# A change to a kernel

A Trainium2 kernel in Tile. Each change is traced through the code before it is run; then its result is given, and at the end why.

## The inputs

From the reference program:

~~~python
D_MODEL = 1024
BATCH = 1
SEQ = 128
DEPTH = 1
DEC_BATCH = 1
DEC_SEQ = 1024
PAST_LEN = 256
GRID_W = 64
N_HEADS_A = 4
HEAD_K = 128
HEAD_V = 128
D_A = N_HEADS_A * HEAD_V
CONV_K = 5
CHUNK = 64
N_GROUPS_B = 4
POOL_WINDOWS = (2, 4, 8, 16)
D_B = 512
GROUP_B = D_B // N_GROUPS_B
D_FF = 2816
N_MOD = 6
EPS = 1e-6
D_IN = 4 * D_A + 4 * N_HEADS_A + D_B + 2 * D_MODEL
kernel_name = "hybrid_deltanet_pool_diffusion_step"
_drawn_inputs = setup_inputs
def setup_inputs(seed: int = 0) -> dict:
    key = jax.random.key(seed)
    ks = jax.random.split(key, 24)
    f32 = jnp.float32
    def nrm(k, shape, scale):
        return jax.random.normal(k, shape, f32) * scale
    dt = jnp.exp(jax.random.uniform(ks[14], (DEPTH, 2, N_HEADS_A), f32, math.log(1e-3), math.log(1e-1)))
    return {
        'x_prompt': nrm(ks[0], (BATCH, SEQ, D_MODEL), 1.0),
        'x_sample': nrm(ks[1], (DEC_BATCH, DEC_SEQ, D_MODEL), 1.0),
        'state_delta': nrm(ks[2], (DEC_BATCH, DEPTH, 2, N_HEADS_A, HEAD_K, HEAD_V), HEAD_K ** -0.5),
        'c': nrm(ks[3], (DEC_BATCH, D_MODEL), 1.0),
        'c_ctx': nrm(ks[4], (D_MODEL,), 1.0),
        'w_mod': nrm(ks[5], (DEPTH, D_MODEL, N_MOD * D_MODEL), 0.5 * D_MODEL ** -0.5),
        'b_mod': nrm(ks[6], (DEPTH, N_MOD * D_MODEL), 0.01),
        'g_pre_mix': 1.0 + nrm(ks[7], (DEPTH, D_MODEL), 0.02),
        'g_post_mix': 1.0 + nrm(ks[8], (DEPTH, D_MODEL), 0.02),
        'g_pre_ffn': 1.0 + nrm(ks[9], (DEPTH, D_MODEL), 0.02),
        'g_post_ffn': 1.0 + nrm(ks[10], (DEPTH, D_MODEL), 0.02),
        'w_in': nrm(ks[11], (DEPTH, D_MODEL, D_IN), D_MODEL ** -0.5),
        'conv_w': nrm(ks[12], (DEPTH, CONV_K, 3 * D_A), CONV_K ** -0.5),
        'a_log': jnp.log(jax.random.uniform(ks[13], (DEPTH, 2, N_HEADS_A), f32, 1.0, 16.0)),
        'dt_bias': dt + jnp.log(-jnp.expm1(-dt)),
        'g_onorm': 1.0 + nrm(ks[15], (DEPTH, HEAD_V), 0.02),
        'w_a_proj': nrm(ks[16], (DEPTH, D_A, D_MODEL), D_A ** -0.5),
        'w_pool': nrm(ks[17], (DEPTH, N_GROUPS_B, GROUP_B, GROUP_B), GROUP_B ** -0.5),
        'pool_scale': 1.0 + nrm(ks[18], (DEPTH, D_B), 0.02),
        'w_b_proj': nrm(ks[19], (DEPTH, D_B, D_MODEL), D_B ** -0.5),
        'w_o': nrm(ks[20], (DEPTH, D_MODEL, D_MODEL), D_MODEL ** -0.5),
        'w_up': nrm(ks[21], (DEPTH, D_MODEL, 2 * D_FF), D_MODEL ** -0.5),
        'w_down': nrm(ks[22], (DEPTH, D_FF, D_MODEL), D_FF ** -0.5),
    }
def setup_inputs(seed=0):
    import zlib
    import numpy as np
    out = dict(_drawn_inputs(seed))
    spreads = {}
    factors = {'state_delta': 5.954,
     'b_mod': 2.935,
     'g_post_mix': 8.0,
     'g_pre_ffn': 22.248,
     'g_post_ffn': 32.565,
     'g_onorm': 37.376,
     'pool_scale': 25.844}
    for name, (base, spread) in spreads.items():
        noise = np.random.default_rng([zlib.crc32(name.encode()), seed]).standard_normal(out[name].shape)
        drawn = base * np.exp(spread * noise) if base else spread * noise
        out[name] = __import__('jax').numpy.asarray(drawn.astype(out[name].dtype))
    for name, factor in factors.items():
        out[name] = (out[name] * factor).astype(out[name].dtype)
    return out
~~~

## The kernel

This version passes the check below. Parts that the changes do not touch are left out, as marked.

~~~python
from collections import deque
from contextlib import ExitStack
import numpy as np
import concourse.bass as bass
import concourse.tile as tile
from concourse import mybir
from concourse._compat import with_exitstack
F32 = mybir.dt.float32
F32R = mybir.dt.float32r
AF = mybir.ActivationFunctionType
ALU = mybir.AluOpType
PSUM = bass.MemoryType.PSUM
DRAM = bass.MemoryType.DRAM
P = 128
# ... lines 15 to 18 left out
NT = T // P
CH = 384
# ... lines 21 to 66 left out
def hybrid_layer(ctx: ExitStack, tc: tile.TileContext, ins, outs, dbg=None):
    nc = tc.nc
    PE, DVE, ACT, POOL, SP = nc.tensor, nc.vector, nc.scalar, nc.gpsimd, nc.sync
# ... lines 70 to 96 left out
    def v3(ap, a, b, o=0):
        return ap[:, o:o + a * b].rearrange("p (a b) -> p a b", b=b)
    def bc_mid(ap, n):
        return ap.rearrange("p (o n) -> p o n", o=1).to_broadcast([ap.shape[0], n, ap.shape[1]])
    def bc_last(ap, n):
        return ap.rearrange("p (n o) -> p n o", o=1).to_broadcast([ap.shape[0], ap.shape[1], n])
# ... lines 103 to 105 left out
    lo_eng, w_dma = [DVE], [SP]
# ... lines 107 to 121 left out
    def w_split():
# ... lines 123 to 131 left out
        if n == P:
            v, t = (x[:, 0:w].rearrange("p (k n) -> p k n", k=8) for x, w in ((hi, 2 * P), (t, P)))
            ACT.activation(out=v[:, :, 0:16], in_=t, func=AF.Copy)
            lo_eng[0].tensor_tensor(out=v[:, :, 16:32], in0=t, in1=v[:, :, 0:16].bitcast(F32), op=ALU.subtract)
            wsplit[i] = (hi, lo)
            return
        ACT.activation(out=hi[:, 0:n], in_=t[:, 0:n], func=AF.Copy)
        lo_eng[0].tensor_tensor(out=lo[:, 0:n], in0=t[:, 0:n], in1=hi[:, 0:n].bitcast(F32), op=ALU.subtract)
# ... lines 140 to 152 left out
    def split(src, hi, lo, eng=DVE):
        ACT.activation(out=hi, in_=src, func=AF.Copy)
        eng.tensor_tensor(out=lo, in0=src, in1=hi.bitcast(F32), op=ALU.subtract)
    turn = [0]
    lo_alt = [DVE]
    def scaled(parts, src, hi, lo):
# ... lines 159 to 162 left out
        for a, b, scale, bias in parts:
            if odd:
                ACT.activation(out=t[:, a:b], in_=src[:, a:b], func=AF.Identity, scale=scale,
                               bias=bias if bias is not None else 0.0)
            elif bias is not None:
                DVE.tensor_scalar(out=t[:, a:b], in0=src[:, a:b], scalar1=scale, scalar2=bias, op0=ALU.mult, op1=ALU.add)
            else:
                DVE.tensor_scalar(out=t[:, a:b], in0=src[:, a:b], scalar1=scale, scalar2=None, op0=ALU.mult)
        def rest():
            ACT.activation(out=hi, in_=t, func=AF.Copy)
            eng = lo_alt[0] if odd else DVE
# ... lines 174 to 202 left out
    with tc.manual_schedule():
# ... lines 204 to 255 left out
        def wcol(src, off, nk, n=P):
            wq.append((src[:, :, off:off + n], (P, nk, n)))
# ... lines 258 to 298 left out
        pt = psd("cs")
        PE.transpose(pt[:, 0:16], csil, ident[0:16, 0:16])
        cT = const.tile([P, 8, 32], F32, name="cT")
        POOL.memset(cT, 0.0)
# ... lines 303 to 306 left out
        def vectors():
            pt = psd("vt")
            PE.transpose(pt[:, 0:nvec], vrow[0:nvec], ident[0:nvec, 0:nvec])
            ACT.copy(out=vcol, in_=pt[:, 0:nvec])
            PE.transpose(pt[:, P:P + 60], crw, ident[0:60, 0:60])
            ACT.copy(out=ccol, in_=pt[:, P:P + 60])
# ... lines 313 to 315 left out
        for t in pad:
            POOL.memset(t[:, 0:2], 0.0)
            POOL.memset(t[:, 130:132], 0.0)
            POOL.memset(t[:, 1156:1158], 0.0)
# ... lines 320 to 339 left out
        def mod_rows(v, part, g_name, slot_i):
# ... lines 341 to 343 left out
            for n in range(2):
                pm = psd("modr")
                PE.matmul(pm[0:2, :], cst[:, C_SEL:C_SEL + 2], part[:, n * 512:(n + 1) * 512], start=True, stop=True)
                cs = slice(n * 512, (n + 1) * 512)
                DVE.tensor_tensor(out=ga[:, cs], in0=pm[0:2, :], in1=ga[:, cs], op=ALU.add)
                DVE.tensor_tensor(out=ga[:, cs], in0=ga[:, cs], in1=gb[:, cs], op=ALU.mult)
# ... lines 350 to 415 left out
        def gemm(nk, act, evac, m=P, w=None, chunks=range(NCH)):
            hi, lo = w or w_get()
            for c in chunks:
                pt = psg()
                o = pt[0:m, 0:CH]
                for k in range(nk):
# ... lines 422 to 425 left out
                    PE.matmul(o, wl, a_hi, start=False, stop=(k == nk - 1))
# ... lines 427 to 436 left out
        def conv_task(dst, m):
# ... lines 438 to 440 left out
            def evac(c, o):
                if c == 0:
                    while old is not None and taps[old]:
                        bg.popleft()()
                    ACT.copy(out=pb[:, 2:130], in_=o[:, 0:128])
                    ACT.copy(out=pb[:, 132:388], in_=o[:, 128:384])
                else:
                    ACT.copy(out=pb[:, 4 + c * CH:4 + (c + 1) * CH], in_=o)
# ... lines 449 to 454 left out
            ACT.activation(out=dst[:, 0:n], in_=pb[:, 0:n], func=AF.Copy, scale=w[0])
# ... lines 456 to 499 left out
        def pool_ops(g, u):
# ... lines 501 to 510 left out
            for half in range(2):
                nr = GRID_H // 2
                a0 = T_CTX + half * nr * GRID_W
                va, vb = v3(t0, nr, LW), v3(t1, nr, LW)
                pads(va[:, :, 0:p], va[:, :, p + GRID_W:LW], out=va[:, :, p:p + GRID_W], in_=v3(u, nr, GRID_W, a0))
                yield
                yield from window_sum(va, vb, GRID_W, w, lambda t, a, b: t[:, :, a:b], v3(s, nr, GRID_W, a0))
            LH = GRID_H + w
            grid = v3(s, GRID_H, GRID_W, T_CTX)
            for half in range(2):
                ncol = GRID_W // 2
                va, vb = v3(t0, LH, ncol), v3(t1, LH, ncol)
                cs = slice(half * ncol, (half + 1) * ncol)
                if half == 0:
                    rc = slot(name="rc")
                    POOL.dma_start(out=rc[:, 0:T], in_=I["rc"][g:g + 1].to_broadcast([P, T]))
                pads(va[:, 0:p], va[:, p + GRID_H:LH], out=va[:, p:p + GRID_H, :], in_=grid[:, :, cs])
                yield
                yield from window_sum(va, vb, GRID_H, w, lambda t, a, b: t[:, a:b, :], grid[:, :, cs])
# ... lines 530 to 550 left out
        def u_task(g, early=None):
            u = slot(name="u")
            def evac(c, o):
                ACT.copy(out=u[:, c * CH:(c + 1) * CH], in_=o)
# ... lines 555 to 566 left out
        def ab_task():
            abt.append(slot(name="ab"))
            hl, _ = w_get()
            for c in range(NCH):
# ... lines 571 to 582 left out
                ACT.copy(out=abt[0][0:32, c * CH:(c + 1) * CH], in_=o)
        gcol = {}
        gc_d = dram.tile([72, P], F32, name="gc_d")
        def gate_prep(fill):
# ... lines 587 to 606 left out
            ACT.copy(out=ab, in_=both[:, 16:32])
# ... lines 608 to 610 left out
            DVE.tensor_tensor(out=w3(xa), in0=ab[:, 0:8, :], in1=bc_last(dtb, NT), op=ALU.add)
            ACT.activation(out=w3(beta), in_=ab[:, 8:16, :], func=AF.Sigmoid)
            DVE.scalar_tensor_tensor(out=ax, in0=xa, scalar=-1.0, in1=xa, op0=ALU.mult, op1=ALU.max)
            ACT.activation(out=e, in_=ax, func=AF.Exp, scale=-1.0)
# ... lines 615 to 627 left out
            DVE.tensor_tensor(out=w3(q), in0=w3(q), in1=bc_last(alg, NT), op=ALU.mult)
# ... lines 629 to 660 left out
        def decay(h, eng):
            D_next[h] = [slot(name="D") for _ in range(2)]
            for d in range(2):
                t = D_next[h][d]
                o = (d * 4 + h) * NT
                SP.dma_start(
                    out=v3(t, NT, P),
# ... lines 668 to 670 left out
            for d in range(2):
# ... lines 672 to 674 left out
                for c in range(0, NT, 3):
                    v = v3(t, 3, P, c * P)
                    eng.tensor_tensor(out=v, in0=v, in1=bc_last(gcol["gc"][:, o + c:o + c + 3], P), op=ALU.subtract)
# ... lines 678 to 683 left out
        def delta_head(h, fill, prev_final):
            def tk(t, c):
                o = tokpos(c * P)
                return t[:, o:o + P]
# ... lines 688 to 700 left out
            ssq = small([P, 16], "ssq", 2)
            kT = slot(name="kT")
            for c in range(NT):
                pt = psd("tr")
                PE.transpose(pt[:, 0:P], tk(kC, c), ident)
                PE.transpose(pt[:, 2 * P:3 * P], tk(qC, c), ident)
                DVE.tensor_copy(out=kT[:, c * P:(c + 1) * P], in_=pt[:, 0:P])
                j1 = small([P, P], "jk", 1)
                ACT.activation(out=j1, in_=pt[:, 0:P], func=AF.Square, accum_out=ssk[:, c:c + 1])
                j2 = small([P, P], "jk", 1)
                ACT.activation(out=j2, in_=pt[:, 2 * P:3 * P], func=AF.Square, accum_out=ssq[:, c:c + 1])
                fill(F_TR)
            ske = small([P, 16], "ske", 2)[:, 0:NT]
            sqe = small([P, 16], "sqe", 2)[:, 0:NT]
            rk = small([P, 16], "rk", 2)[:, 0:NT]
            DVE.tensor_scalar(out=ske, in0=ssk[:, 0:NT], scalar1=EPS, scalar2=None, op0=ALU.add)
            DVE.tensor_scalar(out=sqe, in0=ssq[:, 0:NT], scalar1=EPS, scalar2=None, op0=ALU.add)
            DVE.reciprocal(out=rk, in_=ske)
            bp, bn, bl = [], [], []
            for d in range(2):
                b1 = small([P, 16], f"bp{d}", 2)[:, 0:NT]
                b2 = small([P, 16], f"bn{d}", 2)[:, 0:NT]
                b3 = small([P, 16], f"bl{d}", 2)[:, 0:NT]
                DVE.tensor_tensor(out=b1, in0=gcs("beta", d), in1=rk, op=ALU.mult)
                DVE.tensor_scalar(out=b2, in0=b1, scalar1=-1.0, scalar2=None, op0=ALU.mult)
                DVE.tensor_tensor(out=b3, in0=b1, in1=gcs("edl", d), op=ALU.mult)
                bp.append(b1)
                bn.append(b2)
                bl.append(b3)
            W = [slot(name="W") for _ in range(2)]
            for c in range(NT):
                pt = psd("gk")
                PE.matmul(pt[:, 0:P], tk(kC, c), tk(kC, c), start=True, stop=True)
                PE.matmul(pt[:, P:2 * P], tk(kC, c), tk(qC, c), start=True, stop=True)
                fill(F_GK)
                cs = slice(c * P, (c + 1) * P)
                for d in range(2):
                    DVE.scalar_tensor_tensor(out=W[d][:, cs], in0=pt[:, 0:P], scalar=bn[d][:, c:c + 1],
                                             in1=IN[d][:, cs], op0=ALU.mult, op1=ALU.mult)
                for d in range(2):
                    DVE.tensor_tensor(out=IN[d][:, cs], in0=pt[:, P:2 * P], in1=IN[d][:, cs], op=ALU.mult)
            Wv = [v3(w, NT, P) for w in W]
            WD = slot(name="WD")
            WDv = WD[:, 0:2 * NT * 32].rearrange("p (d c s) -> p d c s", d=2, c=NT)
            for b in range(4):
                bs = slice(32 * b, 32 * b + 32)
                DVE.transpose(out=WDv[bs, 0], in_=Wv[0][bs, :, bs])
                ACT.copy(out=WDv[bs, 1], in_=Wv[1][bs, :, bs])
            for d in range(2):
                SP.dma_start(out=sw_d[d].rearrange("c b r s -> (b r) c s"), in_=WDv[:, d])
            WB, XB = slot(name="WB"), slot(name="XB")
            SP.dma_start(out=XB[0:72, 0:1024], in_=I["eye32"])
            SP.dma_start(out=WB[0:72, 0:1024], in_=sw_d.rearrange("d c b r s -> (d c b) (r s)"))
            nk = sqrt_cols(ske, NT, False)
            nq = sqrt_cols(sqe, NT, True)
            DVE.tensor_scalar(out=nq, in0=nq, scalar1=SCALE, scalar2=None, op0=ALU.mult)
            next(prev_final, None)
            fill(F_D1 * 0.4)
            pop(4)
            fill(F_D1 * 0.6)
            vT = slot(name="vT")
            wb = WB[0:72, 0:1024].rearrange("p (r s) -> p r s", s=32)
            xb = XB[0:72, 0:1024].rearrange("p (r c) -> p r c", c=32)
            tt = WD
            for s in range(31):
                n, m = 31 - s, s + 1
                o = tt[0:72, 0:n * m].rearrange("p (r c) -> p r c", c=m)
                DVE.tensor_tensor(out=o, in0=wb[:, s + 1:32, s:s + 1].to_broadcast([72, n, m]),
                                  in1=xb[:, s:s + 1, 0:m].to_broadcast([72, n, m]), op=ALU.mult)
                DVE.tensor_tensor(out=xb[:, s + 1:32, 0:m], in0=xb[:, s + 1:32, 0:m], in1=o, op=ALU.add)
                fill(F_SUB)
                if s == 8:
                    next(prev_final, None)
                    until(f"v{h}")
                    flush_bg()
                    silu_pending()
                    vC = qkvC.pop(h)[2]
                if s in (14, 16, 18):
                    c = 3 * (s // 2 - 7)
                    cs = slice(c * P, (c + 3) * P)
# ... lines 781 to 789 stand in the diff
            for d in range(2):
                POOL.memset(X[d][:, 0:T], 0.0)
            XT64 = slot(name="XT64")
            XT = v3(XT64, NT, 64)
            POOL.memset(XT64[:, 0:NT * 64], 0.0)
            XS = slot(name="XS")
            XDv = [v3(XS, NT, 32, d * NT * 32) for d in range(2)]
            XTbv, QTv = v3(XS, NT, 32, 2 * NT * 32), v3(XS, NT, 32, 3 * NT * 32)
            silu_pending(1)
            for d in range(2):
                SP.dma_start(out=XDv[d], in_=sx_d[d].rearrange("c b r s -> (b r) c s"))
            for b in range(4):
                bs = slice(32 * b, 32 * b + 32)
                SP.dma_start(out=Xv[1][bs, :, bs], in_=sx_d[1, :, b].rearrange("c r s -> r c s"))
            for b in range(2):
                bs = slice(32 * b, 32 * b + 32)
                SP.dma_start(out=XT[bs, :, bs], in_=sx_d[0, :, b].rearrange("c r s -> r c s"))
            pop(4)
            fill(F_D2)
            silu_pending(1)
            DVE.transpose(out=XTbv, in_=XDv[1])
            for b in range(4):
                bs = slice(32 * b, 32 * b + 32)
                DVE.transpose(out=Xv[0][bs, :, bs], in_=XDv[0][bs])
            for b in range(2):
                bs = slice(32 * b, 32 * b + 32)
                b2 = slice(64 + 32 * b, 96 + 32 * b)
                ACT.copy(out=XT[b2, :, bs], in_=XTbv[b2])
            fill(1000)
            l1a = psd("l1a")
            lv = v3(l1a, NT, 32)
            for c in range(NT):
                for p_, q_ in ((0, 1), (2, 3)):
                    pp, qq = slice(32 * p_, 32 * p_ + 32), slice(32 * q_, 32 * q_ + 32)
                    PE.matmul(lv[pp, c], Wv[1][qq, c, pp], XTbv[qq, c], start=True, stop=True,
                              tile_position=(32 * q_, 32 * p_))
                    PE.matmul(lv[qq, c], Wv[0][pp, c, qq], XDv[0][pp, c], start=True, stop=True,
                              tile_position=(32 * p_, 32 * q_))
                if c % 3 == 2:
                    fill(F_L1)
            DVE.tensor_copy(out=QTv, in_=lv)
            fill(F_M)
            l1b, l1c = psd("l1b"), psd("l1c")
            lb, lc = v3(l1b, NT, 32), v3(l1c, NT, 32)
            for c in range(NT):
                for p_, q_ in ((0, 1), (2, 3)):
                    pp, qq = slice(32 * p_, 32 * p_ + 32), slice(32 * q_, 32 * q_ + 32)
                    PE.matmul(lb[qq, c], QTv[pp, c], Xv[1][pp, c, pp], start=True, stop=True,
                              tile_position=(32 * p_, 32 * q_))
                    PE.matmul(lb[pp, c], QTv[qq, c], Xv[0][qq, c, qq], start=True, stop=True,
                              tile_position=(32 * q_, 32 * p_))
                PE.matmul(lc[64:96, c], Xv[1][64:96, c, 64:96], QTv[64:96, c], start=True, stop=True,
                          tile_position=(64, 64))
                PE.matmul(lc[32:64, c], Xv[0][32:64, c, 32:64], QTv[32:64, c], start=True, stop=True,
                          tile_position=(32, 32))
                if c % 3 == 2:
                    fill(F_L1)
            DVE.tensor_copy(out=XT[64:96, :, 32:64], in_=lc[64:96])
            ACT.copy(out=XT[32:64, :, 0:32], in_=lc[32:64])
            ACT.copy(out=Xv[1][32:64, :, 0:32], in_=lb[32:64])
            DVE.tensor_copy(out=Xv[0][64:96, :, 96:128], in_=lb[64:96])
            ACT.copy(out=Xv[1][96:128, :, 64:96], in_=lb[96:128])
            DVE.tensor_copy(out=Xv[0][0:32, :, 32:64], in_=lb[0:32])
            fill(F_M)
            lo_, hi_ = slice(0, 64), slice(64, 128)
            Q2v = v3(XT64, NT, 64, NT * 64)
            parts = ((0, 5), (5, 9))
            for c0, c1 in parts:
                l2 = v3(psd("l2a"), 8, 64)
                for c in range(c0, c1):
                    PE.matmul(l2[lo_, c - c0], Wv[1][hi_, c, lo_], XT[hi_, c], start=True, stop=True,
                              tile_position=(64, 0))
                    PE.matmul(l2[hi_, c - c0], Wv[0][lo_, c, hi_], XT[lo_, c], start=True, stop=True,
                              tile_position=(0, 64))
                    if c in (2, 6):
                        fill(F_L2)
                DVE.tensor_copy(out=Q2v[:, c0:c1], in_=l2[:, 0:c1 - c0])
                fill(F_M)
            for c0, c1 in parts:
                l2 = v3(psd("l2b"), 8, 64)
# ... lines 870 to 876 left out
                ACT.copy(out=Xv[1][hi_, c0:c1, lo_], in_=l2[hi_, 0:c1 - c0])
                DVE.tensor_copy(out=Xv[0][lo_, c0:c1, hi_], in_=l2[lo_, 0:c1 - c0])
                fill(F_M)
            if h == 0:
# ... lines 881 to 885 left out
                dump("vT", vT[:, 0:T])
                dump("kT", kT[:, 0:T])
                dump("nk", nk)
# ... lines 889 to 895 left out
            def late_o():
# ... lines 897 to 903 left out
                for d in range(2):
# ... lines 905 to 910 left out
                    else:
                        DVE.tensor_tensor(out=o, in0=half(p5, d), in1=o, op=ALU.add)
                        if part[d] is not None:
                            POOL.tensor_tensor(out=o, in0=o, in1=part[d], op=ALU.add)
# ... lines 915 to 922 left out
            def step(cf, cb):
# ... lines 924 to 926 left out
                if not first:
                    p1, p4 = psd("p1"), psd("p4")
                    for d in range(2):
                        PE.matmul(half(p1, d), tk(kC, cc[d]), S[d], start=True, stop=True)
                    for d in range(2):
                        c = cc[d]
                        r[d] = small([P, P], "rr", 3)
                        DVE.scalar_tensor_tensor(out=r[d], in0=half(p1, d), scalar=gcs("negc", d, c),
                                                 in1=vT[:, c * P:(c + 1) * P], op0=ALU.mult, op1=ALU.add)
                    for d in range(2):
                        PE.matmul(half(p4, d), tk(qC, cc[d]), S[d], start=True, stop=True)
                    fill(F_S1)
                else:
                    r = [vT[:, 0:P]] * 2
# ... lines 941 to 951 left out
                for d in range(2):
                    c = cc[d]
                    v1[d] = small([P, P], "v1", 4)
                    ACT.activation(out=v1[d], in_=half(p2, d), func=AF.Copy, scale=bp[d][:, c:c + 1])
                    if not first:
                        part[d] = small([P, P], "ou", 4)
                        ACT.activation(out=part[d], in_=half(p4, d), func=AF.Copy, scale=gcs("egc", d, c))
# ... lines 959 to 980 left out
            dk = decay(h + 1, POOL) if h + 1 < H else iter(())
# ... lines 982 to 989 left out
            def final():
# ... lines 991 to 996 left out
                if h < H - 1:
                    POOL.tensor_tensor(out=v3(oa, NT, P), in0=v3(oa, NT, P), in1=bc_last(ro, P), op=ALU.mult)
# ... lines 999 to 1002 left out
                for c in range(NCH):
                    pt = psd("oT")
                    if h == H - 1:
                        o3 = v3(oa, 3, P, c * CH)
                        DVE.tensor_tensor(out=o3, in0=o3, in1=bc_last(ro[:, 3 * c:3 * c + 3], P), op=ALU.mult)
# ... lines 1008 to 1012 left out
                    if h == H - 1:
                        cs = slice(c * CH, (c + 1) * CH)
                        split(ya[:, cs], ya_hi[h][:, cs], ya_lo[h][:, cs])
# ... lines 1016 to 1037 left out
        def pool_proj():
# ... lines 1039 to 1043 left out
            for g in GORD:
# ... lines 1045 to 1047 left out
                for c in range(NCH):
                    cs = slice(c * CH, (c + 1) * CH)
                    pt = psg()
                    wh, wl = hi[:, g * P:(g + 1) * P], lo[:, g * P:(g + 1) * P]
                    PE.matmul(pt[:, 0:CH], wh, dh[:, cs], start=True, stop=False)
                    PE.matmul(pt[:, 0:CH], wh, dl[:, cs], start=False, stop=False)
                    PE.matmul(pt[:, 0:CH], wl, dh[:, cs], start=False, stop=True)
                    scaled([(0, CH, vc("pool_scale", g), None)], pt[:, 0:CH], yh[:, cs], yl[:, cs])()
# ... lines 1056 to 1058 left out
        def yb_task(m):
            t = slot(name="sg")
            def evac(c, o):
                ACT.copy(out=t[:, c * CH:(c + 1) * CH], in_=o)
            yield from gemm(4, yb_at, evac)
            SP.dma_start(out=mb_d[m], in_=t[:, 0:T])
        def gb_task(m):
            t = slot(name="sg")
            POOL.dma_start(out=t[:, 0:T], in_=mb_d[m])
            def evac(c, o):
                cs = slice(c * CH, (c + 1) * CH)
                ACT.activation(out=o, in_=o, func=AF.Sigmoid)
                DVE.tensor_tensor(out=t[:, cs], in0=o, in1=t[:, cs], op=ALU.mult)
            yield from gemm(8, h_at, evac)
            POOL.dma_start(out=mb_d[m], in_=t[:, 0:T])
            dump(f"mb{m}", t[:, 0:T])
        def ga_task(m):
            s = slot(name="sga")
            def evac(c, o):
                ACT.activation(out=s[:, c * CH:(c + 1) * CH], in_=o, func=AF.Sigmoid)
            yield from gemm(8, h_at, evac)
            ACT.dma_start(out=sg_d[m], in_=s[:, 0:T])
        pre_t = {}
        def pre_load(m):
            if m < 8:
                pre_t[m] = slot(name="mbl"), slot(name="sgl")
                SP.dma_start(out=pre_t[m][0][:, 0:T], in_=mb_d[m])
                SP.dma_start(out=pre_t[m][1][:, 0:T], in_=sg_d[m])
        def pre_task(m):
            if m == 0:
                pre_load(0)
            pre_load(m + 1)
            mb, sg = pre_t[m]
            def evac(c, o):
                cs = slice(c * CH, (c + 1) * CH)
                t = small([P, CH], "sp", 4)
                DVE.tensor_tensor(out=t, in0=o, in1=sg[:, cs], op=ALU.mult)
                POOL.tensor_tensor(out=mb[:, cs], in0=t, in1=mb[:, cs], op=ALU.add)
            yield from gemm(3, ya_at, evac)
        MODS = [(v, n) for v in (2, 4, 3, 5) for n in range(2)]
        mod_q = deque()
        mod_i = [0]
        mod_part = []
        mod_late = []
        mod_buf = []
        def mod_ahead():
            tiles = mod_buf.pop() if mod_buf else [slot(name="wm") for _ in range(4)]
            mod_q.append(mod_load(*MODS[mod_i[0]], tiles))
            mod_i[0] += 1
        def mod_end():
            while mod_late:
                mod_late.pop()()
        def mod_step():
            v, n = MODS[mod_i[0] - len(mod_q)]
            if n == 0:
                mod_part.append(slot(name="part"))
            mod_buf.append(mod_q.popleft())
            mod_half(mod_part[0], n, mod_buf[-1])
            if n == 0:
                return
            part = mod_part.pop()
            def end():
                if v == 2:
                    mod_rows(2, part, "g_post_mix", 0)
                elif v == 4:
                    mod_cols(4, part, A2)
                    make_A(A2, "g_pre_ffn")
                elif v == 3:
                    mod_cols(3, part, B2)
                else:
                    mod_rows(5, part, "g_post_ffn", 1)
            mod_late.append(end)
        def with_mod(task, ahead=True):
            yield from task
            mod_end()
            mod_step()
            if ahead:
                mod_ahead()
            else:
                mod_buf.clear()
            yield 3000
        def mark(name):
            done.add(name)
            return
            yield
        done = set()
        def gemm_stream():
            mod_ahead()
            yield from u_task(GORD[0], early[0])
            yield from u_task(GORD[1], early[1])
            for g in GORD[2:]:
# ... lines 1150 to 1156 stand in the diff
            for m in range(8):
                yield from yb_task(m)
            yield from mark("yb")
            for h in range(H):
                yield from z_task(h)
                yield from mark(f"z{h}")
                for i, (kind, m) in enumerate(GATES[h]):
                    if i == N_FIRST and h + 1 < H:
                        yield from qkv_tasks(h + 1)
                    if m == 7 and kind == "a":
                        for k in range(H - 1):
                            ya_load(k)
                    yield from (ga_task if kind == "a" else gb_task)(m)
            flush_bg()
            for m in range(8):
                yield from pre_task(m)
            yield from mark("end")
        stream = gemm_stream()
        debt = [0.0]
        stopped = [None]
        def fill(ns):
            debt[0] += ns
            while debt[0] > 0 and "end" not in done:
                if stopped[0] in done:
                    debt[0] = 0.0
                    return
                x = next(stream, None)
                if x is None:
                    break
                debt[0] -= x
        def until(name):
            while name not in done:
                next(stream, None)
        early = []
        def norm_k(k, c, pt=None):
            if c == 0:
                h_hi.append(slot(F32R, "hh"))
                h_lo.append(slot(F32R, "hl"))
            norm_mod(pt or norm_T(xt[c], k), c, A1, B1, k, *h_at(k, c))
        def early_mm(k, c, tiles=slice(0, 2)):
            a_hi, a_lo = h_at(k, c)
            for (hi, lo), acc in early[tiles]:
                if c < len(acc):
                    wh, wl = hi[:, k * P:(k + 1) * P], lo[:, k * P:(k + 1) * P]
                    PE.matmul(acc[c], wh, a_hi, start=(k == 0), stop=False)
                    PE.matmul(acc[c], wh, a_lo, start=False, stop=False)
                    PE.matmul(acc[c], wl, a_hi, start=False, stop=(k == 7))
        units = [(k, c) for c in range(2) for k in range(2)] + [(k, c) for c in range(2) for k in range(2, 4)]
        units += [(k, 2) for k in range(4)] + [(k, c) for s in range(2, 4) for c in range(NCH) for k in (2 * s, 2 * s + 1)]
        lag = 3
        def early_step(i):
            norm_k(*units[i])
            if i >= lag:
                early_mm(*units[i - lag], slice(0, 1) if i - lag < 4 else slice(0, 2))
        vectors()
        run(x_norm(0))
        mods = [mod_slice(s) for s in range(4)]
        next(mods[0])
        first = [norm_T(xt[0], k) for k in range(2)]
        next(mods[0])
        early.append((w_get(), [psg()[:, 0:CH] for _ in range(3)]))
        for k in range(2):
            norm_k(k, 0, first[k])
        run(x_norm(1))
        next(mods[1])
        for i in (2, 3):
            early_step(i)
        next(mods[1])
        early.append((w_get(), [psd()[:, 0:CH] for _ in range(2)]))
        norm = x_norm(2)
        for i in range(4, 8):
            early_step(i)
            early_mm(*units[i - 4], slice(1, 2))
            next(norm)
        for i in range(8, len(units)):
            if i in (9, 14):
                next(mods[2 if i == 9 else 3])
            early_step(i)
            if i in (10, 15):
                next(mods[2 if i == 10 else 3])
# ... lines 1237 to 1243 stand in the diff
        gate_prep(fill)
        dk = decay(0, DVE)
        next(dk)
        flush_bg()
        for _ in range(3):
            silu_pending(1)
            fill(2500)
        for _ in dk:
            fill(1500)
        until("yb")
        bg_n[:] = 0, 0
        yb_hi = yb_lo = None
        w_dma[0] = ACT
        final = iter(())
        for h in range(H):
            if h:
                until(f"k{h}")
            flush_bg()
            silu_pending()
            final = delta_head(h, lambda ns, f=FH[h]: fill(ns * f), final)
            if h + 1 < H:
                until(f"z{h}")
        until("z3")
        next(final)
        lo_eng[0], w_dma[0] = DVE, SP
        sg_t = {}
        mh = [[None] * 3 for _ in range(NCH)]
        ml = [[None] * 3 for _ in range(NCH)]
        def merge(c, wa):
            ah, al = ya_at(H - 1, c)
            later = deque()
            for m in range(8):
                g = m // 3
                ks = slice((m % 3) * CH, (m % 3 + 1) * CH)
                ws = slice(m * P, (m + 1) * P)
                mb, sg = (x[:, c * CH:(c + 1) * CH] for x in pre_t[m])
                if m % 3 == 0:
                    mh[c][g], ml[c][g] = slot(F32R, "mh"), slot(F32R, "ml")
                o = (psd if c else psg)("pa")[:, 0:CH]
                PE.matmul(o, wa[0][:, ws], ah, start=True, stop=False)
                PE.matmul(o, wa[0][:, ws], al, start=False, stop=False)
                PE.matmul(o, wa[1][:, ws], ah, start=False, stop=True)
                DVE.tensor_tensor(out=sg, in0=o, in1=sg, op=ALU.mult)
                (DVE if c == 0 and m % 2 else POOL).tensor_tensor(out=mb, in0=sg, in1=mb, op=ALU.add)
                if c == NCH - 1:
                    del pre_t[m]
                later.append((mb, mh[c][g][:, ks], ml[c][g][:, ks]))
                if len(later) > 2:
                    split(*later.popleft())
                yield 490
            while later:
                split(*later.popleft())
                yield 490
        war = slot(name="wr")
        SP.dma_start(out=war[:, 0:D], in_=w_a[:, 3])
        fill(F_E1)
        wa = slot(F32R, "wah"), slot(F32R, "wal")
        split(war[:, 0:D], wa[0][:, 0:D], wa[1][:, 0:D])
        next(final, None)
        flush_bg()
        for m, _ in enumerate(merge(0, wa)):
            fill(F_E3)
            if m == 3:
                until("end")
        G1 = []
        for cond in range(2):
            s = slot(name="G1")
            SP.dma_start(out=s[:, 0:D], in_=grow_d[cond:cond + 1, :].to_broadcast([P, D]))
            G1.append(s)
        og_t, xr_t = {}, {}
        kept = {}
        def o_gemm(c, tail=None):
            for half in range(2):
                acc = [psg("o") if half == 0 else psd("o") for _ in range(3)]
                for i4 in range(4):
                    n, kp = O_ORD[c][4 * half + i4]
                    whi, wlo = kept.pop((n, kp), None) or w_get()
                    if half and i4 > 1 and c < NCH - 1:
                        kept[n, kp] = whi, wlo
                    if tail:
# ... lines 1324 to 1352 left out
        def modulate(pt, c, k, out):
            turn[0] += 1
            for a, b, cond in [(0, P, 0), (P, CH, 1)] if c == 0 else [(0, CH, 1)]:
                A, B = A2[:, cond, k:k + 1], B2[:, cond, k:k + 1]
                if c == 1 or turn[0] % 2:
                    ACT.activation(out=out[:, a:b], in_=pt[:, a:b], func=AF.Identity, scale=A, bias=B)
# ... lines 1359 to 1388 left out
        def h3_at(k):
            cs = slice((k % 3) * CH, (k % 3 + 1) * CH)
            return h3h[k // 3][:, cs], h3l[k // 3][:, cs]
        def o_norm(c):
# ... lines 1393 to 1412 left out
            for i in range(3):
                if c:
                    ACT.activation(out=og[i][:, 0:D], in_=og[i][:, 0:D], func=AF.Copy, scale=rs2[:, i:i + 1])
# ... lines 1416 to 1446 left out
        def weave(main, other, scale=1.0):
            for t in other:
                t *= scale
# ... lines 1450 to 1461 left out
        def up_load(u):
            if u < NFF:
                off = (u % 2) * 2816 + (u // 2) * 2 * P
                wr[u] = [slot(name="wr") for _ in range(2)]
                for j in range(2):
                    SP.dma_start(out=v3(wr[u][j], 4, 2 * P), in_=w_up[:, 4 * j:4 * j + 4, off:off + 2 * P])
# ... lines 1468 to 1484 left out
        def w_block(u, b):
            j, i = int(b[1]) - 1, int(b[0]) - 1
            return v3(wr[u][j], 4, 2 * P)[:, :, i * P:(i + 1) * P]
        dn_pool.close()
        more = ctx.enter_context(tc.tile_pool(name="more", bufs=1))
        def plan_first():
            s = slot(name="hs")
            hi, lo = (more.tile([P, 1024], F32R, tag="fr", bufs=2, name=f"u0{t}") for t in "hl")
            for i, (u, o) in enumerate(plan[0][1]):
                a, b, op = SUMS[o]
                DVE.tensor_tensor(out=v3(s, 4, P, 512 * i), in0=w_block(u, a), in1=w_block(u, b), op=op)
# ... lines 1496 to 1498 left out
        def plan_sums(j, eng=POOL):
# ... lines 1500 to 1502 left out
            for i, (u, o) in enumerate(plan[j][1]):
                if o in SUMS:
                    a, b, op = SUMS[o]
                    eng.tensor_tensor(out=v3(s, 4, P, 512 * i), in0=w_block(u, a), in1=w_block(u, b), op=op)
            sums_t[j] = s
        def plan_split(j):
# ... lines 1509 to 1516 left out
            else:
                for i, (u, o) in enumerate(ops):
                    src = v3(sums_t[j], 4, P, 512 * i) if o in SUMS else w_block(u, o)
                    split(src, v3(hi, 4, P, 512 * i), v3(lo, 4, P, 512 * i))
# ... lines 1521 to 1526 left out
        def down_ops(j, x, y):
            s, t = slot(name="fs"), slot(name="fs")
            hs, h0, h1 = slice(0, 1024), slice(0, 512), slice(512, 1024)
            POOL.tensor_tensor(out=s[:, hs], in0=x[:, hs], in1=y[:, hs], op=ALU.add)
            POOL.tensor_tensor(out=t[:, h0], in0=x[:, h0], in1=y[:, h1], op=ALU.add)
            POOL.tensor_tensor(out=t[:, h1], in0=x[:, h1], in1=x[:, h0], op=ALU.subtract)
            POOL.tensor_tensor(out=y[:, h0], in0=y[:, h0], in1=y[:, h1], op=ALU.subtract)
            def store():
                for i, (src, n) in enumerate(((s, 2), (t, 2), (y, 2), (x, 1))):
                    SP.dma_start(out=fo_d[j, 2 * i:2 * i + n].rearrange("i p n -> p i n"), in_=v3(src, n, 512))
# ... lines 1537 to 1539 left out
        def up_unit(u, tiles, n):
# ... lines 1541 to 1568 left out
            def use(i, o):
                if i in (1, 5, 2):
                    key = {1: (1, 1), 5: (0, 1), 2: (1, 0)}[i]
                    blk[key] = part(*key)
                    ACT.copy(out=blk[key], in_=o)
                    if i == 2:
                        blk[0, 0] = part(0, 0)
                        add(blk[0, 0], blk[1, 1], blk[0, 1], ALU.subtract, POOL)
                        add(blk[1, 1], blk[1, 1], blk[1, 0], ALU.subtract, POOL)
# ... lines 1578 to 1593 left out
                for key in [k for k, n in left.items() if n == 0]:
                    del left[key]
                    out(*key, blk[key], DVE if key[0] == key[1] else POOL)
# ... lines 1597 to 1654 left out
        def wd_load(f, half):
            if f not in wd_t:
                wd_t[f] = slot(name="wd")
            cs = slice(half * 512, (half + 1) * 512)
            SP.dma_start(out=wd_t[f][:, cs], in_=w_dn[f * P:(f + 1) * P, cs])
# ... lines 1660 to 1699 left out
        def f_load(key):
# ... lines 1701 to 1703 left out
            if key[0] == "c":
                _, i, j = key
                n = min(3, NJ - j)
                SP.dma_start(out=v3(t, 3, P)[:, 0:n], in_=f8_d[2 * j + (i == 5):2 * (j + n - 1) + (i == 5) + 1:2].rearrange(
                    "f p n -> p f n"))
            elif n == 2 and key[0][0] == key[1][0]:
                (i, j), v = key[0], v3(t, 2, 512)
# ... lines 1711 to 1729 left out
        def fin_ss(t, n):
            cs = slice(n * 512, (n + 1) * 512)
            sumsq(ct[t][:, cs], stat[:, 3 * (1 - n), t:t + 1])
            DVE.tensor_tensor(out=ct[t][:, cs], in0=ct[t][:, cs], in1=G2[0 if t == 0 else 1][:, cs], op=ALU.mult)
# ... lines 1734 to 1743 left out
        def gather(i, p, o):
# ... lines 1745 to 1750 left out
            if i < 4:
                ACT.copy(out=c21 if i == 2 else c11 if i == 1 else c12, in_=o)
# ... lines 1753 to 1760 left out
        def fin_last(p):
# ... lines 1762 to 1767 left out
            ACT.activation(out=s, in_=stat[:, 3, p:p + 1], func=AF.Sqrt, scale=1.0 / D, bias=q)
# ... lines 1769 to 1775 left out
            for n, src in enumerate((y, ct[p][:, 512:D])):
                cs = slice(n * 512, (n + 1) * 512)
                DVE.scalar_tensor_tensor(out=ct[p][:, cs], in0=src, scalar=r, in1=xr[:, cs], op0=ALU.mult,
                                         op1=ALU.add)
                SP.dma_start(out=dst[:, cs], in_=ct[p][:, cs])
# ... lines 1781 to 1856 left out
        def plain(key):
# ... lines 1858 to 1868 left out
            if j == NJ - 1:
                if i == 2:
                    ct[8] = slot(name="acc")
                for n in range(2):
                    c = ct[8][:, n * 512:(n + 1) * 512]
                    if i == 2:
                        ACT.copy(out=c, in_=b[n])
# ... lines 1876 to 1985 left out
    data = {name: np.ascontiguousarray(inputs[name]) for name in _INS}
# ... lines 1987 to 1998 left out
~~~

## The check

Each version is built for the chip and then run in the instruction-level simulator with its race detector on. The run must end, and the outputs must be finite and agree with the reference within bounds. A version can fail by a data race, a semaphore race, a deadlock, NaN or inf, wrong values, a read of memory that it has not written, or a refusal by the build. The simulator fills memory that was never written with NaN and refuses most reads of bytes that still belong to an earlier tile. Tile gives a tile its slot at its first write; tiles of one tag take their slots in the order in which the code first writes them, while other ready work may be reordered; a deadlock over slots is found when the kernel is built. The race detector takes semaphore waits and drains, with what follows from them, as order. Queue order serves between TensorE's matmuls and transposes, except in the row-tile case below; on another engine it does not order a compute instruction's write after an earlier compute instruction's read, whatever the distance. It also counts as data races, when nothing orders them, two engines on one PSUM bank and 32-partition quadrant, reads included; two matmuls from different row tiles of one tiling mode into one bank and quadrant; and two Pool instructions in which different Q7 cores both read or both write the same 16 partitions, the cores being counted from each operand's start partition. A wait on an engine's compute instruction covers its earlier compute instructions. Most reads of SBUF or PSUM bytes last written under another tensor's name are refused, padding included.

## Change 1, to the kernel above

~~~diff
--- before.py
+++ after.py
@@ -781,9 +781,9 @@
                     pt = psd("tv")
                     for i in range(3):
                         PE.transpose(pt[:, i * P:(i + 1) * P], tk(vC, c + i), ident)
-                    ACT.copy(out=vT[:, cs], in_=pt[:, 0:CH])
-                    POOL.tensor_tensor(out=v3(vT, 3, P, c * P), in0=v3(vT, 3, P, c * P), in1=bc_last(nk[:, c:c + 3], P),
-                                       op=ALU.mult)
+                    for i in range(3):
+                        ACT.activation(out=vT[:, (c + i) * P:(c + i + 1) * P], in_=pt[:, i * P:(i + 1) * P], func=AF.Copy,
+                                       scale=nk[:, c + i:c + i + 1])
             SP.dma_start(out=sx_d.rearrange("d c b r s -> (d c b) (r s)"), in_=XB[0:72, 0:1024])
             X = [slot(name="X") for _ in range(2)]
             Xv = [v3(x, NT, P) for x in X]
@@ -1150,7 +1150,6 @@
                 yield from with_mod(u_task(g))
             yield from with_mod(ab_task())
             yield from qkv_tasks(0, lambda t, j: with_mod(t, j < 2))
-            lo_eng[0] = POOL
             yield from mark("qkv0")
             yield from pool_proj()
             mod_end()
@@ -1237,7 +1236,6 @@
         norm_end()
         for i in range(len(units) - lag, len(units)):
             early_mm(*units[i])
-        lo_alt[0] = POOL
         xt = None
         until("qkv0")
         fill(4000)
~~~

### Trace

1. The diff, hunk by hunk.
 - Hunk at 781: inside the `for s in range(31)` loop of `delta_head`, at s in (14, 16, 18), one ACT copy of `pt[:, 0:CH]` into `vT[:, cs]` plus a POOL multiply by `nk` in place become three ACT activations with `scale=nk[:, c+i:c+i+1]`. Touches the PSUM tile `tv`, SBUF `vT`, and `nk`.
 - Hunk at 1150: `lo_eng[0] = POOL` goes, so `w_split` keeps DVE for the low part.
 - Hunk at 1237: `lo_alt[0] = POOL` goes, so `scaled` keeps DVE in its odd branch.

2. Indices of the new activations. For s = 14, c = 3*(7-7) = 0; s = 16 gives c = 3; s = 18 gives c = 6. With i = 0..2 the destination columns are (c+i)*128 to (c+i+1)*128: 0..384, 384..768, 768..1152. Together they cover the same `cs = slice(c*P, (c+3)*P)`. The source columns i*128..(i+1)*128 are exactly where the transposes `pt[:, i * P:(i + 1) * P]` wrote. No column is left unwritten.

3. Does the scale column mean the same as before? Formerly `bc_last(nk[:, c:c + 3], P)` with the view `v3(vT, 3, P, c * P)`: element (p, a, b) is multiplied by nk[p, c+a]. Now block i is multiplied by nk[p, c+i]. These agree. `nk` must have at least 9 columns: `sqrt_cols(ske, NT, False)` works on NT = 9 columns, since T is 1152 (three chunks of 384), so c+i reaches 8. In bounds.

4. Is `nk` written before the first read? `nk = sqrt_cols(ske, NT, False)` is called before the loop, and the old POOL read took place at the same point, so the tile is live there. The body of `sqrt_cols` is left out. The new reader is ACT; Tile follows the tile's accesses and issues the wait from nk's writer. If that writer is ACT itself, the Trainium skill's VectorE page warns that an accumulator result used as the next op's scale can be stale without a semaphore; Tile tracks read-after-write dependencies and generates the semaphores. `tc.manual_schedule()` governs order; waits still come from the tracker, as `ACT.activation(out=v1[d], ..., scale=bp[d][:, c:c + 1])` already needs across engines.

5. Operand legality. ACT reads PSUM fp32 and writes SBUF fp32, and the ScalarE page of the Trainium skill allows a per-partition [128,1] pointer scale. `func=AF.Copy` with a pointer scale appears already in `ACT.activation(out=v1[d], in_=half(p2, d), func=AF.Copy, scale=bp[d][:, c:c + 1])`, the same shapes and memories. No bias is passed. The build has nothing new to refuse.

6. PSUM conflict? The bank of `pt` was read by one ACT instruction after three transposes; now by three ACT instructions. All on one engine, one bank. A later tile of that tag takes this bank only after all accessors of `pt` release. No DVE or PE access sits between.

7. Does anything depend on the removed POOL multiply? Readers of `vT` are `step` (DVE `in1=vT[...]`, `r = [vT[:, 0:P]] * 2` feeding PE) and the dump. Each now depends on ACT as writer. Following POOL work is `POOL.memset(X[d][:, 0:T], 0.0)`; X slots carry their own release waits on earlier accessors, so a wait formerly covered through POOL's order is emitted directly.

8. Hunks two and three. `lo_eng, w_dma = [DVE], [SP]`, and later `lo_eng[0], w_dma[0] = DVE, SP`, so the list stays at DVE throughout on the printed lines. The low part reads SBUF `t` and `hi.bitcast(F32)`, legal on DVE, which ran the same lines before the switch. In `scaled`, `eng = lo_alt[0] if odd else DVE` likewise yields DVE, already the initial and even value. All tiles involved are full-partition, start partition 0 on the printed lines, so no quadrant mismatch arises.

9. Can DVE order create a cycle over slots? A split on DVE queued behind a head's DVE work waits for its weight DMA and ACT copy. With program-order emission, a DVE split precedes its matmuls in the code, and its inputs' DMAs were issued earlier in the code. `w_dma[0] = ACT` puts later loads on ACT's queue; their slot waits concern earlier splits. A cycle would need an instruction waiting on one later in code order; moving an instruction to another in-order queue at the same code position adds only backward edges. The tags and the order of first writes do not change, as no tile is added or dropped and each first write keeps its place in the code.

10. Values: the product of the fp32 transpose with nk is the same multiplication, and the subtraction is in fp32 on either engine. Copy tables are present in every set, so scale does not bring a missing function.

11. Forecast: the riskiest new access is ACT's pointer read of `nk[:, c + i:c + i + 1]`, closed by the earlier `nk = sqrt_cols(ske, NT, False)` with Tile's tracked wait. No fault followed from any step; a pass is expected.

Verdict before the run: it passes the check (chance of passing: 90 in 100).

### Result

The version passed the check. It also gave the right result on a Trainium2 chip.

## Why change 1 passed

A near version read memory that it had not written, or went out of bounds:

~~~text
RuntimeError: Attempt to read data for sbuf tensor vT343_2446 (id: 300) accessed memory that's potentially conflicting with
  - ybl202_1514 (line 84, id: 184)
~~~

From that version to this one:

~~~diff
--- before.py
+++ after.py
@@ -783,5 +783,5 @@
                         PE.transpose(pt[:, i * P:(i + 1) * P], tk(vC, c + i), ident)
                     for i in range(3):
-                        ACT.activation(out=tk(vT, c + i), in_=pt[:, i * P:(i + 1) * P], func=AF.Copy,
+                        ACT.activation(out=vT[:, (c + i) * P:(c + i + 1) * P], in_=pt[:, i * P:(i + 1) * P], func=AF.Copy,
                                        scale=nk[:, c + i:c + i + 1])
             SP.dma_start(out=sx_d.rearrange("d c b r s -> (d c b) (r s)"), in_=XB[0:72, 0:1024])
~~~

The easiest place to break is the column index of the new destination. The source and its partner are indexed differently: the transposes read `tk(vC, c + i)`, where `tk` goes through `tokpos`, while `vT` is laid out as plain blocks of 128 columns, as `vT[:, c * P:(c + 1) * P]` in `step` shows. The passing line writes `vT[:, (c + i) * P:(c + i + 1) * P]`; with c = 0, 3, 6 and i = 0, 1, 2 these nine blocks cover columns 0 to 1152 without a gap, which is what the later readers take.

The near version differs only in `out=tk(vT, c + i)`. That puts the blocks at `tokpos` positions. The `tokpos` body is left out, but `pb[:, 2:130]` and `pb[:, 132:388]` suggest that the padded layout it serves skips columns. Some columns in `vT`'s plain blocks were then never written, and a read of `vT343_2446` met bytes still belonging to `ybl202_1514`, as the message says. Which reader met them the message does not name; likely one of the `vT` reads in `step`.

The scale is right because block i takes `nk[:, c + i:c + i + 1]`, the factor that `bc_last(nk[:, c:c + 3], P)` gave it before. Both Pool removals leave `DVE` in lists that begin with it.

The trace in hindsight. The forecast was right. Step 2 decided it: nine blocks of 128 columns, 0 to 1152, all written. Step 3 matched the scale to the old multiply. Step 9 claims too much: `with tc.manual_schedule():` gives the program-order emission, but a first write can wait for a slot that an instruction later in the code frees, so "adds only backward edges" does not by itself exclude a cycle; the passing run settles that no deadlock arose. Steps 4 and 8 rested on left-out bodies, `sqrt_cols` and parts of `w_split` and `scaled`; the pass settles these doubts for the simulator, and the correct chip result shows the values. Step 11 named `nk` as the riskiest access; the near run shows the destination index was the more fragile one, which step 2 had closed.

To carry over. When one wide write is split into per-block writes, check that each destination uses the index map of that buffer's readers, not the map of the source, and that the blocks together cover every column read.
